# A change to a kernel

A Trainium2 kernel in raw Bass. Each change is traced through the code before it is run; then its result is given, and at the end why.

## The inputs

From the reference program:

~~~python
D_MODEL = 2048
BATCH = 1
SEQ = 512
DEPTH = 1
CHUNK = 64
HEAD_DIM = 64
EPS = 1e-5
A_Q_HEADS = 16
A_KV_HEADS = 4
A_GROUP = A_Q_HEADS // A_KV_HEADS
A_WINDOW = 128
A_PREV_CHUNKS = A_WINDOW // CHUNK - 1
A_WIDTH = A_Q_HEADS * HEAD_DIM
A_KV_WIDTH = A_KV_HEADS * HEAD_DIM
B_HEADS = 16
B_PREV_CHUNKS = 8
B_REL_CLIP = 256
B_WIDTH = B_HEADS * HEAD_DIM
IN_WIDTH = A_WIDTH + 2 * A_KV_WIDTH + 3 * B_WIDTH
D_FF = 4 * D_MODEL
NEG_INF = -1e30
kernel_name = "gated_chunk_hybrid_swa_relbias_encoder"
_drawn_inputs = setup_inputs
def setup_inputs(seed: int = 0) -> dict:
    key = jax.random.key(seed)
    ks = jax.random.split(key, 16)
    f32 = jnp.float32
    def w(k, shape, fan_in):
        return jax.random.normal(k, shape, f32) * (fan_in ** -0.5)
    return {
        "x": jax.random.normal(ks[0], (BATCH, SEQ, D_MODEL), f32),
        "norm_mix_g": 1.0 + 0.05 * jax.random.normal(ks[1], (DEPTH, D_MODEL), f32),
        "w_in": w(ks[2], (DEPTH, D_MODEL, IN_WIDTH), D_MODEL),
        "a_sinks": 0.5 * jax.random.normal(ks[3], (DEPTH, A_KV_HEADS, A_GROUP), f32),
        "b_rel_bias": 0.1 * jax.random.normal(ks[4], (DEPTH, B_HEADS, 2 * B_REL_CLIP + 1), f32),
        "w_branch_a": w(ks[5], (DEPTH, A_WIDTH, D_MODEL), A_WIDTH),
        "w_branch_b": w(ks[6], (DEPTH, B_WIDTH, D_MODEL), B_WIDTH),
        "w_gate": w(ks[7], (DEPTH, D_MODEL, 2 * D_MODEL), D_MODEL),
        "w_out": w(ks[8], (DEPTH, D_MODEL, D_MODEL), D_MODEL),
        "norm_mlp_g": 1.0 + 0.05 * jax.random.normal(ks[9], (DEPTH, D_MODEL), f32),
        "w_mlp_in": w(ks[10], (DEPTH, D_MODEL, D_FF), D_MODEL),
        "w_mlp_out": w(ks[11], (DEPTH, D_FF, D_MODEL), D_FF),
        "norm_final_g": 1.0 + 0.05 * jax.random.normal(ks[12], (D_MODEL,), f32),
    }
def setup_inputs(seed=0):
    import zlib
    import numpy as np
    out = dict(_drawn_inputs(seed))
    spreads = {}
    factors = {'norm_mix_g': 4.055, 'a_sinks': 52.776, 'b_rel_bias': 8.0, 'norm_mlp_g': 2.921}
    for name, (base, spread) in spreads.items():
        noise = np.random.default_rng([zlib.crc32(name.encode()), seed]).standard_normal(out[name].shape)
        drawn = base * np.exp(spread * noise) if base else spread * noise
        out[name] = __import__('jax').numpy.asarray(drawn.astype(out[name].dtype))
    for name, factor in factors.items():
        out[name] = (out[name] * factor).astype(out[name].dtype)
    return out
~~~

## The kernel

This version passes the check below. Parts that the changes do not touch are left out, as marked.

~~~python
from contextlib import ExitStack
import numpy as np
import concourse.bass as bass
from concourse import mybir
F32 = mybir.dt.float32
F32R = mybir.dt.float32r
ALU = mybir.AluOpType
ACT = mybir.ActivationFunctionType
AX = mybir.AxisListType
P = 128
D = 2048
SEQ = 512
CHUNK = 64
DH = 64
A_HEADS, A_KV, B_HEADS = 16, 4, 16
HEADS = A_HEADS + B_HEADS
A_WIDTH, A_KVW, B_WIDTH = A_HEADS * DH, A_KV * DH, B_HEADS * DH
REL = 256
D_FF = 4 * D
EPS = 1e-5
MASKED = -1e30
LOWEST = -3.0e38
KB = D // P
TT = SEQ // P
CB = 256
KU = 4
QC = 512
LAND, SPLIT = 4, 2
FC = D_FF // D
CB_CHUNK = D // CB
STRIP = 512
REL_ROW = 640
BLOCKS = ([("k", "a", 0), ("v", "a", 0), ("q", "a", 0), ("q", "a", 1), ("k", "b", 0), ("q", "a", 2),
# ... lines 34 to 40 left out
SCORES_AT = [13 + 2 * k for k in range(16)] + [46, 48, 51, 53, 56, 59, 62, 65, 68, 71, 74, 76, 78, 81, 83, 85]
TURN_AT = [n + 1 for n in SCORES_AT]
PV_AT = [n + 2 for n in SCORES_AT]
PV_AT[28] = 81
def block_no(kind, mixer, index):
    return BLOCKS.index((kind, mixer, index))
def ready_count(c):
    return sum(kind != "g" for kind, _, _ in BLOCKS[:c + 1])
def slot_of(mixer, g):
    return 1 if mixer == "a" else g % 2
def head_tiles(h):
    out, at = [], 0
    for t in range(TT):
        first = max(0, t - 1) if h < A_HEADS else 0
        n = (t - first + 1) * P
        if h < A_HEADS:
            bank, col = ((4, 0), (4, P), (5, 0), (5, 2 * P))[t]
        else:
            bank, col = ((4, 0), (4, P), (5, 0), (6, 0))[t]
        out.append((first, n, bank, col, at))
        at += n
    return out
def bank_end(h, t):
    tiles = head_tiles(h)
    return max(i for i in range(TT) if tiles[i][2] == tiles[t][2]) + 1
PV_BANK = 7
PROBS = sum(n for _, n, _, _, _ in head_tiles(HEADS - 1))
def build(nc, x, w_in, a_sinks, b_rel_bias, w_branch_a, w_branch_b, w_gate, w_out,
          w_mlp_in, w_mlp_out, norm_final_g, norm_gains, identity_in, alibi_in, out):
    rel_rows = nc.dram_tensor("rel_rows", (B_HEADS, REL_ROW), F32, kind="Internal").ap()
    x_tiles = x[0].rearrange("(t p) d -> p t d", p=P)
    out_tiles = out[0].rearrange("(t p) d -> p t d", p=P)
    def rows(w):
        return w[0].rearrange("(k p) n -> p k n", p=P)
    win, wga, wba, wbb = rows(w_in), rows(w_gate), rows(w_branch_a), rows(w_branch_b)
    wout, wup, wdown = rows(w_out), rows(w_mlp_in), rows(w_mlp_out)
    with ExitStack() as ctx:
        def sb(name, shape, dt=F32, into=ctx):
            return into.enter_context(nc.sbuf_tensor(name, shape, dt))
        def sem(name):
            return ctx.enter_context(nc.semaphore(name))
        bank = ctx.enter_context(nc.psum_tensor("bank", [P, 8, 512], F32))
        landing = sb("landing", [P, LAND, 1024])
        w_hi = sb("w_hi", [P, SPLIT, 1024], F32R)
        w_lo = sb("w_lo", [P, SPLIT, 1024], F32R)
        stream = sb("stream", [P, TT * D])
        xn_hi = sb("xn_hi", [P, KB, SEQ], F32R)
        xn_lo = sb("xn_lo", [P, KB, SEQ], F32R)
        side = sb("side", [P, 4096])
# ... lines 90 to 93 left out
        stat = sb("stat", [P, 6, TT])
# ... lines 95 to 112 left out
        at_hi = sb("at_hi", [P, KB, SEQ], F32R)
        at_lo = sb("at_lo", [P, KB, SEQ], F32R)
        gain_row = sb("gain_row", [P, D])
        x_tok = stream[:].rearrange("p (t d) -> p t d", t=TT)
# ... lines 117 to 125 left out
        def v_part(s, part):
            return v_parts[:, s, :, :, part * DH:(part + 1) * DH].rearrange("p t h d -> p (t h) d")
# ... lines 128 to 147 left out
        squared = sem("squared")
        others_squared = sem("others_squared")
        stat_step = sem("stat_step")
        var_ready = sem("var_ready")
        ones_ready = sem("ones_ready")
        root_ready = sem("root_ready")
        diagonal_ready = sem("diagonal_ready")
        row_made = sem("row_made")
        row_ready = sem("row_ready")
        turned = sem("turned")
        norm_hi = sem("norm_hi")
        norm_lo = sem("norm_lo")
        scaled_ready = sem("scaled_ready")
        unit_landed = [sem(f"unit_landed{s}") for s in range(LAND)]
        unit_hi = sem("unit_hi")
        unit_lo = sem("unit_lo")
        unit_used = sem("unit_used")
# ... lines 165 to 189 left out
        gain3_landed = sem("gain3_landed")
        tile_done = sem("tile_done")
        tile_added = sem("tile_added")
        relu_done = sem("relu_done")
        sq_done = sem("sq_done")
        hidden_hi = sem("hidden_hi")
        hidden_lo = sem("hidden_lo")
        final_ready = sem("final_ready")
        stored = sem("stored")
        B2 = UNITS1 // 4
        LOOP2, PER2 = 3, 6
        B2_END = B2 + LOOP2 * PER2
        B3 = B2_END + 2
        B4 = B3 + 8
        N_BLOCKS1 = len(BLOCKS)
        NBR = D // CB
        SQUARED_X = 4 * 2
        FIRST_PAIRS, PAIRS = (4, 6, 0, 2, 0, 2, 4, 6), (0, 2, 4, 6, 0, 2, 4, 6)
        ROUND = 4 * (TT - 1)
        SPREAD_BANK = 6
        def quad_of(phase3, q):
            return 4 * ((q + 1) % 2) if phase3 else 4 * (q % 2)
        def turned_bank(i, second):
            return quad_of(True, i // 4) + i % 4 if second else 2 + i % 6
        block = ctx.enter_context(nc.Block())
        @block.sync
        def _(sp):
            def load(b, u, src, width):
                s = u % LAND
                if not (isinstance(b, int) and b == 0):
                    sp.wait_ge(unit_lo, 4 * b + (u - LAND + 1))
                dst = landing[:, s, :].rearrange("p (k n) -> p k n", n=width)
                sp.dma_start(dst, src).then_inc(unit_landed[s], 16)
            def load_block(b, w, col, units=4):
                for u in range(units):
                    load(b, u, w[:, KU * u:KU * (u + 1), bass.ds(col, CB)], CB)
            def strip(h):
                if h >= 2:
                    sp.wait_ge(biased, TT * (h - 1))
                if h < A_HEADS:
                    sp.dma_start(strips[:, h % 2, 0:2 * P], alibi_in[h]).then_inc(strip_landed[h % 2], 16)
                else:
                    if h == A_HEADS:
                        sp.wait_ge(rel_stored, 16)
                    row = bass.AP(rel_rows.tensor, (h - A_HEADS) * REL_ROW, [[1, P], [1, STRIP]])
                    sp.dma_start(strips[:, h % 2, :], row).then_inc(strip_landed[h % 2], 16)
            def load_x(g):
                cols = slice(g * QC, (g + 1) * QC)
                sp.dma_start(x_tok[:, :, cols], x_tiles[:, :, cols]).then_inc(x_landed[g], 16)
# ... lines 239 to 259 left out
            def load_branches(b, nb):
                for u in range(2):
                    load(b, u, wba[:, KU * u:KU * (u + 1), bass.ds(nb * CB, CB)], CB)
                for u in range(2):
                    load(b, 2 + u, wbb[:, KU * u:KU * (u + 1), bass.ds(nb * CB, CB)], CB)
# ... lines 265 to 272 left out
            for q in range(4):
                for u in range(8):
                    cols = slice(q * QC, (q + 1) * QC)
                    load(B3 + 2 * q + u // 4, u % 4, wout[:, 2 * u:2 * u + 2, cols], QC)
                    if u == 5:
                        for r in ((0, 1) if q == 0 else (q + 1,) if q < 3 else ()):
                            if r < 2:
                                sp.wait_ge(merged, NBR)
                            else:
                                sp.wait_ge(tile_added, TT * (r - 1))
                            sp.dma_start(x_again[:, r % 2], x_tiles[:, :, r * QC:(r + 1) * QC])\
                                .then_inc(x2_landed[r % 2], 16)
            def load_up(b, col):
                for j in range(CB_CHUNK):
                    load_block(b + j, wup, col + j * CB)
            def load_down(b, k):
                for q in range(4):
                    for u in range(8):
                        load(b + 2 * q + u // 4, u % 4,
                             wdown[:, bass.ds(k + 2 * u, 2), q * QC:(q + 1) * QC], QC)
            load_up(B4, 0)
            sp.dma_start(gain_row[:], norm_final_g.rearrange("(o d) -> o d", o=1).partition_broadcast(P))\
                .then_inc(gain3_landed, 16)
            with sp.Fori(0, FC - 1) as f:
                load_down(f * 16 + (B4 + 8), f * KB)
                load_up(f * 16 + (B4 + 16), f * D + D)
            last = B4 + 16 * (FC - 1) + 8
            load_down(last, KB * (FC - 1))
            for u in range(8):
                load(last + 8 + u // 4, u % 4, wdown[:, KB * (FC - 1) + 2 * u:KB * (FC - 1) + 2 * u + 2, 3 * QC:], QC)
            for t in range(TT):
                for half in range(2):
                    sp.wait_ge(final_ready, 4 * t + 2 * half + 2)
                    cols = slice(half * D // 2, (half + 1) * D // 2)
                    sp.dma_start(out_tiles[:, t, cols], x_tok[:, t, cols]).then_inc(stored, 16)
            sp.wait_ge(stored, 16 * 2 * TT)
        @block.scalar
        def _(act):
            def split(b, u):
                s = u % SPLIT
                act.wait_ge(unit_landed[u % LAND], 16 * b + 16)
                if not (isinstance(b, int) and 4 * b + u < SPLIT):
                    act.wait_ge(unit_used, 4 * b + (u - SPLIT + 1))
                nc.scalar.activation(w_hi[:, s, :], landing[:, u % LAND, :], ACT.Copy).then_inc(unit_hi, 1)
            def norm_block(i, second, x_hi):
                act.wait_ge(turned, KB * second + i + 1)
                nc.scalar.activation(x_hi[:, i, :], bank[:, turned_bank(i, second), :], ACT.Copy,
                                     scale=gains[:, second, i:i + 1]).then_inc(norm_hi, 1)
            def roots(t0, t1, count):
                act.wait_ge(var_ready, count)
                nc.scalar.activation(stat[:, 2, t0:t1], stat[:, 1, t0:t1], ACT.Sqrt).then_inc(root_ready, 1)
            def rms_to_all(count):
                act.wait_ge(row_made, count)
                nc.scalar.activation(rms_row[:], bank[:, SPREAD_BANK, :], ACT.Copy).then_inc(row_ready, 1)
            def evacuate(c):
                kind, mixer, i = BLOCKS[c]
# ... lines 329 to 344 left out
            def exponentials(h):
                act.wait_ge(max_ready, h + 1)
                if h < A_HEADS:
                    nc.scalar.activation(sink_exp[:], neg_max[:], ACT.Exp, bias=sinks[:, h:h + 1])
                for t, (_, n, _, _, at) in enumerate(head_tiles(h)):
                    nc.scalar.activation(probs[:, at:at + n], probs[:, at:at + n], ACT.Exp,
                                         bias=neg_max[:, t:t + 1], accum_out=row_sum[:, t:t + 1])\
                        .then_inc(exp_done, 1)
            def turned_probs(h):
                for t, (first, n, bk, col, _) in enumerate(head_tiles(h)):
                    act.wait_ge(pt_done, TT * h + bank_end(h, t))
                    nc.scalar.activation(pt_hi[:, t, first * P:first * P + n], bank[:, bk, col:col + n], ACT.Copy)\
                        .then_inc(pt_hi_done, 1)
            def attended(h):
                act.wait_ge(pv_done, h + 1)
                o = (h % 2) * DH
                if h >= 2:
                    act.wait_ge(att_ready, h - 1)
                nc.scalar.activation(from_v_lo[o:o + DH, :], bank[DH:P, PV_BANK, :], ACT.Copy)\
                    .then_inc(att_lo, 1)
            def stage(n):
                if n in PV_AT:
                    attended(PV_AT.index(n))
                if n in SCORES_AT:
                    exponentials(SCORES_AT.index(n))
                if n in TURN_AT:
                    turned_probs(TURN_AT.index(n))
                if n % KU == 0:
                    evacuate(n // KU - 1)
# ... lines 374 to 404 left out
            def outputs_hi(groups):
                for g in groups:
                    if g == KB // 2 - 1:
                        act.wait_ge(att_ready, HEADS)
                    nc.scalar.activation(at_hi[:, 2 * g:2 * g + 2, :], feat[:, 2 * g:2 * g + 2, :], ACT.Copy)\
                        .then_inc(at_hi_done, 1)
# ... lines 411 to 415 left out
            def gates(s, m, nb):
                act.wait_ge(scaled_ready, 2 * nb + (m + 1 + N_BLOCKS1 - 4))
                nc.scalar.activation(gate[:, s, m], gate[:, s, m], ACT.Sigmoid).then_inc(gate_ready, 1)
# ... lines 419 to 438 left out
            def merged_part(nb):
                act.wait_ge(merged, nb + 1)
                nc.scalar.activation(xn_hi[:, 2 * nb:2 * nb + 2, :], feat[:, 2 * nb:2 * nb + 2, :], ACT.Copy)\
                    .then_inc(merged_hi, 1)
            merged_part(0)
            split(B2_END, 2)
            merged_part(1)
            split(B2_END, 3)
            merged_part(2)
            for u in range(4):
                split(B2_END + 1, u)
                merged_part(3 + u)
            def sum_squares(q, t):
                unused = at_lo[:, TT * q + t, :]
                nc.scalar.activation(unused, x_tok[:, t, q * QC:(q + 1) * QC], ACT.Square,
                                     accum_out=squares[:, t, q:q + 1]).then_inc(squared, 1)
            def out_quarter(b, first_tile, prev, extra=None):
                for u in range(8):
                    split(b + u // 4, u % 4)
                    if u == 1 and extra is not None:
                        extra()
                    if u == 2 and prev is not None:
                        for t in range(TT):
                            act.wait_ge(tile_added, first_tile + t + 1)
                            sum_squares(prev, t)
                    if u in (5, 6) and prev is not None:
                        for i in (0, 1):
                            norm_block(4 * prev + 2 * (u - 5) + i, 1, at_hi)
            def last_tiles(first_tile, t0, t1, count):
                for t in range(t0, t1):
                    act.wait_ge(tile_added, first_tile + 3 * TT + t + 1)
                    sum_squares(3, t)
                roots(t0, t1, count)
            out_quarter(B3, 0, None, lambda: merged_part(NBR - 1))
            for q in range(1, 4):
                out_quarter(B3 + 2 * q, TT * (q - 1), q - 1)
            split(B4, 0)
            split(B4, 1)
# ... lines 477 to 481 left out
            rms_to_all(2)
            def hidden(j, count):
                act.wait_ge(relu_done, count + 1)
                nc.scalar.activation(xn_hi[:, 2 * j:2 * j + 2, :].rearrange("p b n -> p (b n)"), relu_z, ACT.Square)\
                    .then_inc(hidden_hi, 1)
            def up(b, count, started):
                for j in range(1 if started else 0, CB_CHUNK):
                    for u in range(4):
                        split(b + j, u)
                        if u == 1 and j:
                            hidden(j - 1, count + (j - 1))
            def down(b, count):
                for q in range(4):
                    for u in range(8):
                        split(b + 2 * q + u // 4, u % 4)
                        if q == 0 and u == 1:
                            hidden(CB_CHUNK - 1, count + (CB_CHUNK - 1))
            up(B4, 0, True)
            with act.Fori(0, FC - 1) as f:
                down(f * 16 + (B4 + 8), f * CB_CHUNK)
                up(f * 16 + (B4 + 16), f * CB_CHUNK + CB_CHUNK, False)
            last = B4 + 16 * (FC - 1) + 8
            tiles_before = 4 * TT + 4 * TT * (FC - 1)
            for q in range(5):
                for u in range(8):
                    split(last + 2 * q + u // 4, u % 4)
                    if q == 0 and u == 1:
                        hidden(CB_CHUNK - 1, CB_CHUNK * FC - 1)
                    if 0 < q < 4 and u == 2:
                        for t in range(TT):
                            act.wait_ge(tile_added, tiles_before + TT * (q - 1) + t + 1)
                            sum_squares(q - 1, t)
                    if q == 4 and u == 2:
                        last_tiles(tiles_before, 0, 2, 3)
            last_tiles(tiles_before, 2, 4, 4)
        @block.vector
        def _(dve):
            steps = [0]
            def step(ins):
                steps[0] += 1
                ins.then_inc(stat_step, 1)
                dve.wait_ge(stat_step, steps[0])
            def split(b, u):
                s = u % SPLIT
                dve.wait_ge(unit_hi, 4 * b + (u + 1))
                nc.vector.tensor_tensor(w_lo[:, s, :], landing[:, u % LAND, :], w_hi[:, s, :].bitcast(F32),
                                        ALU.subtract).then_inc(unit_lo, 1)
            def inverse_rms(t0, t1, squares_count, roots_count):
                dve.wait_ge(squared, squares_count)
                total, v, root, r, a, c = (stat[:, k, t0:t1] for k in range(6))
                step(nc.vector.tensor_reduce(total, squares[:, t0:t1, :], AX.X, ALU.add))
                nc.vector.tensor_scalar(v, total, 1.0 / D, EPS, ALU.mult, ALU.add).then_inc(var_ready, 1)
                dve.wait_ge(root_ready, roots_count)
                step(nc.vector.reciprocal(r, root))
                step(nc.vector.tensor_tensor(a, r, r, ALU.mult))
                step(nc.vector.tensor_tensor(c, a, v, ALU.mult))
                step(nc.vector.tensor_scalar(a, c, -0.5, 1.5, ALU.mult, ALU.add))
                step(nc.vector.tensor_tensor(c, r, a, ALU.mult))
                return c
            def to_rows(t_inverse):
                shape = [P, TT, P]
                nc.vector.tensor_tensor(rms_diagonal, identity[:].unsqueeze(1).broadcast_to(shape),
                                        t_inverse.unsqueeze(2).broadcast_to(shape), ALU.mult)\
                    .then_inc(diagonal_ready, 1)
            def norm_block(i, second, x_hi, x_lo):
                dve.wait_ge(norm_hi, KB * second + i + 1)
                nc.vector.scalar_tensor_tensor(out=x_lo[:, i, :], in0=bank[:, turned_bank(i, second), :],
                                               scalar=gains[:, second, i:i + 1], in1=x_hi[:, i, :].bitcast(F32),
                                               op0=ALU.mult, op1=ALU.subtract).then_inc(norm_lo, 1)
            def by_token(blocks):
                return rms_row[:].unsqueeze(1).broadcast_to([P, blocks, SEQ])
            def scale(dst, t, g, inverse, gain, done):
                cols = slice(g * QC, (g + 1) * QC)
                nc.vector.scalar_tensor_tensor(out=dst[:, cols], in0=x_tok[:, t, cols], scalar=inverse,
                                               in1=gain[:, cols], op0=ALU.mult, op1=ALU.mult).then_inc(done, 1)
            def scale_block(c):
                kind, mixer, i = BLOCKS[c]
                dve.wait_ge(unit_used, KU * (c + 1))
                if c == 0:
                    dve.wait_ge(row_ready, 1)
                    dve.wait_ge(rel_stored, 16)
                pair = bank[:, 2 * (c % 2):2 * (c % 2) + 2, :]
                if ready_count(c - 1) and (kind != "g" or i == 1):
                    dve.wait_ge(proj_ready, ready_count(c - 1))
                if kind == "g":
                    ins = nc.vector.tensor_tensor(gate[:, i, "ab".index(mixer)], pair, by_token(2), ALU.mult)
                elif kind == "k":
                    ins = nc.vector.tensor_tensor(scaled[:, 0:2, :], pair, by_token(2), ALU.mult)
                elif kind == "v":
                    ins = nc.vector.tensor_tensor(
                        scaled[:, 0:2, :].rearrange("p b (t n) -> p (b t) n", t=2),
                        pair.rearrange("p b (t n) -> p (b t) n", t=2),
                        stat[:, 5, :].unsqueeze(2).broadcast_to([P, TT, CB]), ALU.mult)
                elif mixer == "b":
                    ins = nc.vector.scalar_tensor_tensor(out=scaled[:, 0:2, :], in0=pair, scalar=DH ** -0.5,
                                                         in1=by_token(2), op0=ALU.mult, op1=ALU.mult)
                else:
                    r = (i % 2) * DH
                    for hh in range(4):
                        src = bank[(hh % 2) * DH:(hh % 2 + 1) * DH, 2 * (c % 2) + hh // 2, :]
                        ins = nc.vector.scalar_tensor_tensor(
                            out=scaled[r:r + DH, hh, :], in0=src, scalar=DH ** -0.5,
                            in1=rms_row[r:r + DH, :], op0=ALU.mult, op1=ALU.mult)
                ins.then_inc(scaled_ready, 1)
            def block_lo(c):
                if BLOCKS[c][0] == "g":
                    return
                dve.wait_ge(proj_hi, ready_count(c))
                src, hi, lo = block_parts(c)
                nc.vector.tensor_tensor(lo, src, hi.bitcast(F32), ALU.subtract).then_inc(proj_ready, 1)
# ... lines 592 to 612 left out
            def attended(h):
                dve.wait_ge(att_lo, h + 1)
                o = (h % 2) * DH
                nc.vector.tensor_tensor(feat[o:o + DH, h // 2, :], bank[0:DH, PV_BANK, :],
                                        from_v_lo[o:o + DH, :], ALU.add).then_inc(att_ready, 1)
# ... lines 618 to 630 left out
            def turned_probs(h):
                for t, (first, n, bk, col, _) in enumerate(head_tiles(h)):
                    dve.wait_ge(pt_hi_done, TT * h + bank_end(h, t))
                    nc.vector.tensor_tensor(pt_lo[:, t, first * P:first * P + n], bank[:, bk, col:col + n],
                                            pt_hi[:, t, first * P:first * P + n].bitcast(F32), ALU.subtract)\
                        .then_inc(pt_lo_done, 1)
# ... lines 637 to 694 left out
            def scaled_a(b, s, nb):
                dve.wait_ge(unit_used, 4 * b + 2)
                dve.wait_ge(gate_ready, 2 * nb + 2)
                nc.vector.tensor_tensor(feat[:, bass.ds(2 * nb, 2), :], gate[:, s, 0], bank[:, 0:2, :], ALU.mult)\
                    .then_inc(branch_a, 1)
            def merge_b(b, s, nb):
                dve.wait_ge(unit_used, 4 * b + 4)
                nc.vector.tensor_tensor(gate[:, s, 1], gate[:, s, 1], bank[:, 2:4, :], ALU.mult)\
                    .then_inc(branch_b, 1)
                dve.wait_ge(branch_a, nb + 1)
                dve.wait_ge(branch_b, nb + 1)
                nc.vector.tensor_tensor(feat[:, bass.ds(2 * nb, 2), :], feat[:, bass.ds(2 * nb, 2), :],
                                        gate[:, s, 1], ALU.add).then_inc(merged, 1)
            def gate_logits(b, s, m, nb):
                dve.wait_ge(unit_used, 4 * b + 4)
                dve.wait_ge(merged, nb - 1)
                nc.vector.tensor_tensor(gate[:, s, m], bank[:, 2 * m:2 * m + 2, :], by_token(2), ALU.mult)\
                    .then_inc(scaled_ready, 1)
# ... lines 713 to 736 left out
            def merged_part(nb):
                dve.wait_ge(merged_hi, nb + 1)
                nc.vector.tensor_tensor(xn_lo[:, 2 * nb:2 * nb + 2, :], feat[:, 2 * nb:2 * nb + 2, :],
                                        xn_hi[:, 2 * nb:2 * nb + 2, :].bitcast(F32), ALU.subtract)\
                    .then_inc(merged_lo, 1)
# ... lines 742 to 754 left out
            def tile_complete(k, tiles, before, b):
                if k < tiles - 1:
                    dve.wait_ge(tile_done, before + (k + 1))
                else:
                    dve.wait_ge(unit_used, 4 * b + 8)
            def residual(q, t, before, b):
                tile_complete(t, TT, before, b)
                add_tile(q, t)
            def add_tile(q, t):
                dst = x_tok[:, t, q * QC:(q + 1) * QC]
                nc.vector.tensor_tensor(dst, dst, bank[:, quad_of(False, q) + t, :], ALU.add)\
                    .then_inc(tile_added, 1)
            def residual3(q):
                dve.wait_ge(x2_landed[q % 2], 16 * (q // 2 + 1))
                for t in range(TT):
                    tile_complete(t, TT, (TT - 1) * q, B3 + 2 * q)
                    nc.vector.tensor_tensor(x_tok[:, t, q * QC:(q + 1) * QC], x_again[:, q % 2, t, :],
                                            bank[:, quad_of(True, q) + t, :], ALU.add).then_inc(tile_added, 1)
# ... lines 773 to 793 left out
            def hidden(b, j, pair, count):
                dve.wait_ge(unit_used, 4 * b + 4)
                if j == 0:
                    dve.wait_ge(row_ready, 2)
                relu_pair, square_pair = (buf.rearrange("p (b n) -> p b n", b=2) for buf in (relu_z, relu_sq))
                nc.vector.scalar_tensor_tensor(out=relu_pair, in0=bank[:, pair:pair + 2, :], scalar=0.0,
                                               in1=by_token(2), op0=ALU.max, op1=ALU.mult).then_inc(relu_done, 1)
                dve.wait_ge(relu_done, count + 1)
                nc.vector.tensor_tensor(square_pair, relu_pair, relu_pair, ALU.mult).then_inc(sq_done, 1)
                dve.wait_ge(sq_done, count + 1)
                dve.wait_ge(hidden_hi, count + 1)
                nc.vector.tensor_tensor(xn_lo[:, 2 * j:2 * j + 2, :], square_pair,
                                        xn_hi[:, 2 * j:2 * j + 2, :].bitcast(F32), ALU.subtract)\
                    .then_inc(hidden_lo, 1)
            def up(b, count, started, before):
                for j in range(1 if started else 0, CB_CHUNK):
                    for u in range(4):
                        split(b + j, u)
                        if u == 1 and j:
                            hidden(b + j - 1, j - 1, (FIRST_PAIRS if started else PAIRS)[j - 1], count + (j - 1))
                        if u == 1 and not j and before is not None:
                            for t in range(TT):
                                residual(3, t, before + 3 * (TT - 1), b - 2)
            def down(b, count, before):
                for q in range(4):
                    for u in range(8):
                        split(b + 2 * q + u // 4, u % 4)
                        if q == 0 and u == 1:
                            hidden(b - 1, CB_CHUNK - 1, 6, count + (CB_CHUNK - 1))
                        if q > 0 and u == 1:
                            for t in range(TT):
                                residual(q - 1, t, before + (TT - 1) * (q - 1), b + 2 * (q - 1))
            up(B4, 0, True, None)
            with dve.Fori(0, FC - 1) as f:
                down(f * 16 + (B4 + 8), f * CB_CHUNK, f * ROUND + ROUND)
                up(f * 16 + (B4 + 16), f * CB_CHUNK + CB_CHUNK, False, f * ROUND + ROUND)
            last = B4 + 16 * (FC - 1) + 8
            before = ROUND * FC
            down(last, CB_CHUNK * (FC - 1), before)
            def finish(t, gs, c):
                for g in gs:
                    scale(x_tok[:, t, :], t, g, c, gain_row, final_ready)
            for u in range(8):
                split(last + 8 + u // 4, u % 4)
                if u == 1:
                    for t in (0, 1):
                        tile_complete(t, 2, before + 3 * (TT - 1), last + 6)
                        add_tile(3, t)
                if u == 2:
                    c = inverse_rms(0, 2, SQUARED_X + 16 + 14, 3)
                    dve.wait_ge(gain3_landed, 16)
                if u in (3, 4, 5, 6):
                    finish((u - 3) // 2, (0, 1) if u % 2 else (2, 3), c[:, (u - 3) // 2:(u - 3) // 2 + 1])
            for t in (2, 3):
                tile_complete(t - 2, 2, before + 3 * (TT - 1) + 1, last + 8)
                add_tile(3, t)
            c = inverse_rms(2, 4, SQUARED_X + 16 + 16, 4)
            for t in (2, 3):
                finish(t, range(4), c[:, t - 2:t - 1])
        @block.tensor
        def _(pe):
            def product(dst, a_hi, a_lo, b_hi, b_lo, start, stop, **kw):
                nc.tensor.matmul(dst, a_hi, b_hi, start=start, stop=False, **kw)
                nc.tensor.matmul(dst, a_hi, b_lo, start=False, stop=False, **kw)
                return nc.tensor.matmul(dst, a_lo, b_hi, start=False, stop=stop, **kw)
            def turn(i, second):
                for t in range(TT):
                    ins = nc.tensor.transpose(bank[:, turned_bank(i, second), t * P:(t + 1) * P],
                                              x_tok[:, t, i * P:(i + 1) * P], identity[:])
                ins.then_inc(turned, 1)
            def spread_rms(second):
                pe.wait_ge(ones_ready, second + 1)
                pe.wait_ge(diagonal_ready, second + 1)
                nc.tensor.matmul(bank[:, SPREAD_BANK, :], ones, rms_diagonal.rearrange("p t n -> p (t n)"),
                                 start=True, stop=True).then_inc(row_made, 1)
            def turn_x(i):
                if i == 0:
                    pe.wait_ge(x_start_landed, 16)
                elif i % 4 == 0 or i == 2:
                    pe.wait_ge(x_landed[i // 4], 16)
                if i >= 6:
                    pe.wait_ge(norm_lo, i - 5)
                turn(i, 0)
# ... lines 877 to 892 left out
            def features(b, u, pair, k0, first, last, x_hi, x_lo):
                pe.wait_ge(unit_lo, 4 * b + (u + 1))
                s = u % SPLIT
                wh = w_hi[:, s, :].rearrange("p (k n) -> p k n", n=CB)
                wl = w_lo[:, s, :].rearrange("p (k n) -> p k n", n=CB)
                for nb in range(2):
                    for k in range(KU):
                        cols = slice(nb * P, (nb + 1) * P)
                        ins = product(bank[:, pair + nb, :], wh[:, k, cols], wl[:, k, cols],
                                      x_hi[:, k0 + k, :], x_lo[:, k0 + k, :],
                                      first and k == 0, last and k == KU - 1)
                ins.then_inc(unit_used, 1)
# ... lines 905 to 934 left out
            def turn_probs(h):
                for t, (_, n, bk, col, at) in enumerate(head_tiles(h)):
                    pe.wait_ge(probs_ready, TT * h + t + 1)
                    for k in range(n // P):
                        ins = nc.tensor.transpose(bank[:, bk, col + k * P:col + (k + 1) * P],
                                                  probs[:, at + k * P:at + (k + 1) * P], identity[:])
                    ins.then_inc(pt_done, 1)
# ... lines 942 to 978 left out
            def branches(b, nb):
                pe.wait_ge(scaled_ready, 2 * nb + (N_BLOCKS1 - 1))
                for u in range(2):
                    pe.wait_ge(at_lo_done, 2 * u + 2)
                    features(b, u, 0, KU * u, u == 0, u == 1, at_hi, at_lo)
                pe.wait_ge(scaled_ready, 2 * nb + N_BLOCKS1)
                for u in range(2):
                    pe.wait_ge(at_lo_done, 2 * u + 6)
                    features(b, 2 + u, 2, KB // 2 + KU * u, u == 0, u == 1, at_hi, at_lo)
            def gate_block(b, pair, left):
                pe.wait_ge(branch_b if pair else branch_a, left)
                for u in range(4):
                    features(b, u, 2 * pair, KU * u, u == 0, u == 3, xn_hi, xn_lo)
# ... lines 992 to 999 left out
            pe.wait_ge(branch_a, NBR - 1)
            for u in range(2):
                features(B2_END + 1, u, 0, KU * u, u == 0, u == 1, at_hi, at_lo)
            pe.wait_ge(branch_b, NBR - 1)
            for u in range(2):
                features(B2_END + 1, 2 + u, 2, KB // 2 + KU * u, u == 0, u == 1, at_hi, at_lo)
            def quarter(b, first_bank, before, x_hi, x_lo, ready=None, tiles=range(TT), after=None):
                for u in range(8):
                    pe.wait_ge(unit_lo, 4 * b + (u + 1))
                    s = u % SPLIT
                    wh = w_hi[:, s, :].rearrange("p (k n) -> p k n", n=QC)
                    wl = w_lo[:, s, :].rearrange("p (k n) -> p k n", n=QC)
                    if ready is not None:
                        ready(u)
                    for k in range(2):
                        kb = 2 * u + k
                        for t in tiles:
                            if kb == 0:
                                before(t)
                            cols = slice(t * P, (t + 1) * P)
                            ins = product(bank[:, first_bank + t, :], x_hi[:, kb, cols], x_lo[:, kb, cols],
                                          wh[:, k, :], wl[:, k, :], kb == 0, kb == KB - 1)
                            if kb == KB - 1 and t != tiles[-1]:
                                ins.then_inc(tile_done, 1)
                    ins.then_inc(unit_used, 1)
                    if after is not None:
                        after(u)
            def before3(q):
                def wait(t):
                    if q == 0 and t == 0:
                        pe.wait_ge(att_ready, HEADS)
                    if q == 1 and t == 0:
                        pe.wait_ge(branch_b, NBR)
                    if q >= 2:
                        pe.wait_ge(norm_lo, KB + 4 * (q - 2) + t + 1)
                return wait
            def turn_quarter(q):
                pe.wait_ge(tile_added, TT * (q + 1))
                for i in range(4 * q, 4 * q + 4):
                    turn(i, 1)
# ... lines 1040 to 1053 left out
            def up(b, count, tiles):
                for j in range(0 if tiles is not None else 1, CB_CHUNK):
                    if tiles is None and j >= 4:
                        pe.wait_ge(relu_done, (3, 4, 1, 2)[j - 4])
                    elif j >= 4:
                        pe.wait_ge(relu_done, count + (j - 3))
                    elif tiles is not None:
                        pe.wait_ge(tile_added, tiles + 2 * TT + 2 * j + 2)
                    elif j == 1:
                        pe.wait_ge(row_ready, 2)
                    for u in range(4):
                        features(b + j, u, (PAIRS if tiles is not None else FIRST_PAIRS)[j], KU * u, u == 0, u == 3, at_hi, at_lo)
            def down(b, count, tiles, quarters=range(4)):
                for q in quarters:
                    def before(t, q=q):
                        if q < 2 and t % 2 == 0:
                            pe.wait_ge(relu_done, count + (5 + 2 * q + t // 2))
                        if q >= 2:
                            pe.wait_ge(tile_added, tiles + (TT * (q - 2) + t + 1))
                    def ready(u):
                        pe.wait_ge(hidden_lo, count + (u + 1))
                    quarter(b + 2 * q, quad_of(False, q), before, xn_hi, xn_lo, ready if q == 0 else None)
            up(B4, 0, None)
            with pe.Fori(0, FC - 1) as f:
                tiles = f * (4 * TT) + 4 * TT
                down(f * 16 + (B4 + 8), f * CB_CHUNK, tiles)
                up(f * 16 + (B4 + 16), f * CB_CHUNK + CB_CHUNK, tiles)
            last = B4 + 16 * (FC - 1) + 8
            down(last, CB_CHUNK * (FC - 1), 4 * TT * FC, range(3))
            def before_last(t):
                pe.wait_ge(tile_added, 4 * TT * FC + TT + t + 1)
            quarter(last + 6, quad_of(False, 3), before_last, xn_hi, xn_lo, None, (0, 1))
            quarter(last + 8, quad_of(False, 3), before_last, xn_hi, xn_lo, None, (2, 3))
def last_scores_before_q(mixer, i):
    if mixer == "a":
        return 4 * (i - 1) if i >= 2 else 0
    return A_HEADS if i == 0 else A_HEADS if i == 1 else A_HEADS + 4 * (i - 1)
_INS = ["x", "w_in", "a_sinks", "b_rel_bias", "w_branch_a", "w_branch_b", "w_gate",
        "w_out", "w_mlp_in", "w_mlp_out", "norm_final_g"]
def alibi_strips():
    slopes = (2.0 ** (-8.0 * np.arange(1, A_HEADS + 1) / A_HEADS)).astype(np.float32)
    r, v = np.arange(P)[:, None], np.arange(2 * P)[None, :]
    dist = np.abs(r + v - (P - 1)).astype(np.float32)
    key_chunk = (2 * P - 1 - v) // CHUNK
    query_chunk = 2 + r // CHUNK
    seen = (key_chunk <= query_chunk) & (key_chunk >= query_chunk - 1)
    return np.where(seen[None], -slopes[:, None, None] * dist[None], np.float32(MASKED)).astype(np.float32)
def kernel(**inputs):
# ... lines 1102 to 1108 left out
    for name in [*_INS, *others]:
        a = np.ascontiguousarray(others[name] if name in others else inputs[name])
        arrays[f"in_{name}"] = a
        args.append(nc.dram_tensor(f"in_{name}", a.shape, _mybir.dt.from_np(a.dtype), kind="ExternalInput").ap())
    args.append(nc.dram_tensor("out_0", (1, SEQ, D), F32, kind="ExternalOutput").ap())
# ... lines 1114 to 1117 left out
~~~

## The check

Each version is built for the chip and then run in the instruction-level simulator with its race detector on. The run must end, and the outputs must be finite and agree with the reference within bounds. A version can fail by a data race, a semaphore race, a deadlock, NaN or inf, wrong values, a read of memory that it has not written, or a refusal by the build. The simulator fills memory that was never written with NaN and refuses most reads of bytes that still belong to an earlier tile. The race detector takes semaphore waits and drains, with what follows from them, as order. Queue order serves between TensorE's matmuls and transposes, except in the row-tile case below; on another engine it does not order a compute instruction's write after an earlier compute instruction's read, whatever the distance. It also counts as data races, when nothing orders them, two engines on one PSUM bank and 32-partition quadrant, reads included; two matmuls from different row tiles of one tiling mode into one bank and quadrant; and two Pool instructions in which different Q7 cores both read or both write the same 16 partitions, the cores being counted from each operand's start partition. A wait on an engine's compute instruction covers its earlier compute instructions. Most reads of SBUF or PSUM bytes last written under another tensor's name are refused, padding included.

## Change 1, to the kernel above

~~~diff
--- before.py
+++ after.py
@@ -151,6 +151,8 @@
         var_ready = sem("var_ready")
         ones_ready = sem("ones_ready")
         root_ready = sem("root_ready")
+        inverse_ready = sem("inverse_ready")
+        gained = sem("gained")
         diagonal_ready = sem("diagonal_ready")
         row_made = sem("row_made")
         row_ready = sem("row_ready")
@@ -194,7 +196,8 @@
         sq_done = sem("sq_done")
         hidden_hi = sem("hidden_hi")
         hidden_lo = sem("hidden_lo")
-        final_ready = sem("final_ready")
+        left_ready = sem("left_ready")
+        right_ready = sem("right_ready")
         stored = sem("stored")
         B2 = UNITS1 // 4
         LOOP2, PER2 = 3, 6
@@ -205,8 +208,13 @@
         NBR = D // CB
         SQUARED_X = 4 * 2
         FIRST_PAIRS, PAIRS = (4, 6, 0, 2, 0, 2, 4, 6), (0, 2, 4, 6, 0, 2, 4, 6)
+        LAST_GROUPS = ((0, 2), (2, 3), (3, 4))
         ROUND = 4 * (TT - 1)
         SPREAD_BANK = 6
+        def split_slot(u, kept):
+            if kept:
+                return (buf[:, 2 * u:2 * u + 2, :].rearrange("p k n -> p (k n)") for buf in (at_hi, at_lo))
+            return w_hi[:, u % SPLIT, :], w_lo[:, u % SPLIT, :]
         def quad_of(phase3, q):
             return 4 * ((q + 1) % 2) if phase3 else 4 * (q % 2)
         def turned_bank(i, second):
@@ -298,22 +306,20 @@
                 load_up(f * 16 + (B4 + 16), f * D + D)
             last = B4 + 16 * (FC - 1) + 8
             load_down(last, KB * (FC - 1))
-            for u in range(8):
-                load(last + 8 + u // 4, u % 4, wdown[:, KB * (FC - 1) + 2 * u:KB * (FC - 1) + 2 * u + 2, 3 * QC:], QC)
             for t in range(TT):
-                for half in range(2):
-                    sp.wait_ge(final_ready, 4 * t + 2 * half + 2)
+                for half, ready in enumerate((left_ready, right_ready)):
+                    sp.wait_ge(ready, t + 1)
                     cols = slice(half * D // 2, (half + 1) * D // 2)
                     sp.dma_start(out_tiles[:, t, cols], x_tok[:, t, cols]).then_inc(stored, 16)
             sp.wait_ge(stored, 16 * 2 * TT)
         @block.scalar
         def _(act):
-            def split(b, u):
-                s = u % SPLIT
+            def split(b, u, kept=False):
                 act.wait_ge(unit_landed[u % LAND], 16 * b + 16)
                 if not (isinstance(b, int) and 4 * b + u < SPLIT):
                     act.wait_ge(unit_used, 4 * b + (u - SPLIT + 1))
-                nc.scalar.activation(w_hi[:, s, :], landing[:, u % LAND, :], ACT.Copy).then_inc(unit_hi, 1)
+                hi, _ = split_slot(u, kept)
+                nc.scalar.activation(hi, landing[:, u % LAND, :], ACT.Copy).then_inc(unit_hi, 1)
             def norm_block(i, second, x_hi):
                 act.wait_ge(turned, KB * second + i + 1)
                 nc.scalar.activation(x_hi[:, i, :], bank[:, turned_bank(i, second), :], ACT.Copy,
@@ -448,8 +454,12 @@
             for u in range(4):
                 split(B2_END + 1, u)
                 merged_part(3 + u)
-            def sum_squares(q, t):
+            def sum_squares(q, t, final=False):
                 unused = at_lo[:, TT * q + t, :]
+                if final:
+                    unused = side[:, 2048 + t * QC:2048 + (t + 1) * QC]
+                    if q:
+                        act.wait_ge(squared, SQUARED_X + 16 + TT * (q - 1) + t + 1)
                 nc.scalar.activation(unused, x_tok[:, t, q * QC:(q + 1) * QC], ACT.Square,
                                      accum_out=squares[:, t, q:q + 1]).then_inc(squared, 1)
             def out_quarter(b, first_tile, prev, extra=None):
@@ -464,10 +474,10 @@
                     if u in (5, 6) and prev is not None:
                         for i in (0, 1):
                             norm_block(4 * prev + 2 * (u - 5) + i, 1, at_hi)
-            def last_tiles(first_tile, t0, t1, count):
+            def last_tiles(first_tile, t0, t1, count, final=False):
                 for t in range(t0, t1):
                     act.wait_ge(tile_added, first_tile + 3 * TT + t + 1)
-                    sum_squares(3, t)
+                    sum_squares(3, t, final)
                 roots(t0, t1, count)
             out_quarter(B3, 0, None, lambda: merged_part(NBR - 1))
             for q in range(1, 4):
@@ -502,18 +512,22 @@
                 up(f * 16 + (B4 + 16), f * CB_CHUNK + CB_CHUNK, False)
             last = B4 + 16 * (FC - 1) + 8
             tiles_before = 4 * TT + 4 * TT * (FC - 1)
-            for q in range(5):
+            for q in range(4):
                 for u in range(8):
-                    split(last + 2 * q + u // 4, u % 4)
+                    split(last + 2 * q + u // 4, u if q == 3 else u % 4, q == 3)
                     if q == 0 and u == 1:
                         hidden(CB_CHUNK - 1, CB_CHUNK * FC - 1)
-                    if 0 < q < 4 and u == 2:
+                    if q > 0 and u == 2:
                         for t in range(TT):
                             act.wait_ge(tile_added, tiles_before + TT * (q - 1) + t + 1)
-                            sum_squares(q - 1, t)
-                    if q == 4 and u == 2:
-                        last_tiles(tiles_before, 0, 2, 3)
-            last_tiles(tiles_before, 2, 4, 4)
+                            sum_squares(q - 1, t, True)
+            for group, (t0, t1) in enumerate(LAST_GROUPS):
+                last_tiles(tiles_before, t0, t1, 3 + group, True)
+                act.wait_ge(inverse_ready, 3 + group)
+                act.wait_ge(gained, 3)
+                for t in range(t0, t1):
+                    left = x_tok[:, t, 0:D // 2]
+                    nc.scalar.activation(left, left, ACT.Copy, scale=stat[:, 5, t:t + 1]).then_inc(left_ready, 1)
         @block.vector
         def _(dve):
             steps = [0]
@@ -521,10 +535,10 @@
                 steps[0] += 1
                 ins.then_inc(stat_step, 1)
                 dve.wait_ge(stat_step, steps[0])
-            def split(b, u):
-                s = u % SPLIT
+            def split(b, u, kept=False):
                 dve.wait_ge(unit_hi, 4 * b + (u + 1))
-                nc.vector.tensor_tensor(w_lo[:, s, :], landing[:, u % LAND, :], w_hi[:, s, :].bitcast(F32),
+                hi, lo = split_slot(u, kept)
+                nc.vector.tensor_tensor(lo, landing[:, u % LAND, :], hi.bitcast(F32),
                                         ALU.subtract).then_inc(unit_lo, 1)
             def inverse_rms(t0, t1, squares_count, roots_count):
                 dve.wait_ge(squared, squares_count)
@@ -536,7 +550,8 @@
                 step(nc.vector.tensor_tensor(a, r, r, ALU.mult))
                 step(nc.vector.tensor_tensor(c, a, v, ALU.mult))
                 step(nc.vector.tensor_scalar(a, c, -0.5, 1.5, ALU.mult, ALU.add))
-                step(nc.vector.tensor_tensor(c, r, a, ALU.mult))
+                nc.vector.tensor_tensor(c, r, a, ALU.mult).then_inc(inverse_ready, 1)
+                dve.wait_ge(inverse_ready, roots_count)
                 return c
             def to_rows(t_inverse):
                 shape = [P, TT, P]
@@ -550,10 +565,6 @@
                                                op0=ALU.mult, op1=ALU.subtract).then_inc(norm_lo, 1)
             def by_token(blocks):
                 return rms_row[:].unsqueeze(1).broadcast_to([P, blocks, SEQ])
-            def scale(dst, t, g, inverse, gain, done):
-                cols = slice(g * QC, (g + 1) * QC)
-                nc.vector.scalar_tensor_tensor(out=dst[:, cols], in0=x_tok[:, t, cols], scalar=inverse,
-                                               in1=gain[:, cols], op0=ALU.mult, op1=ALU.mult).then_inc(done, 1)
             def scale_block(c):
                 kind, mixer, i = BLOCKS[c]
                 dve.wait_ge(unit_used, KU * (c + 1))
@@ -814,10 +825,18 @@
                         if u == 1 and not j and before is not None:
                             for t in range(TT):
                                 residual(3, t, before + 3 * (TT - 1), b - 2)
-            def down(b, count, before):
+            def times_gain(q):
+                dve.wait_ge(squared, SQUARED_X + 16 + TT * (q + 1))
+                h = x_tok[:, :, q * QC:(q + 1) * QC]
+                gain = gain_row[:, q * QC:(q + 1) * QC].unsqueeze(1).broadcast_to([P, TT, QC])
+                nc.vector.tensor_tensor(h, h, gain, ALU.mult).then_inc(gained, 1)
+            def down(b, count, before, final=False):
                 for q in range(4):
                     for u in range(8):
-                        split(b + 2 * q + u // 4, u % 4)
+                        kept = final and q == 3
+                        split(b + 2 * q + u // 4, u if kept else u % 4, kept)
+                        if final and q > 0 and u == 4:
+                            times_gain(q - 1)
                         if q == 0 and u == 1:
                             hidden(b - 1, CB_CHUNK - 1, 6, count + (CB_CHUNK - 1))
                         if q > 0 and u == 1:
@@ -829,27 +848,24 @@
                 up(f * 16 + (B4 + 16), f * CB_CHUNK + CB_CHUNK, False, f * ROUND + ROUND)
             last = B4 + 16 * (FC - 1) + 8
             before = ROUND * FC
-            down(last, CB_CHUNK * (FC - 1), before)
-            def finish(t, gs, c):
-                for g in gs:
-                    scale(x_tok[:, t, :], t, g, c, gain_row, final_ready)
-            for u in range(8):
-                split(last + 8 + u // 4, u % 4)
-                if u == 1:
-                    for t in (0, 1):
-                        tile_complete(t, 2, before + 3 * (TT - 1), last + 6)
-                        add_tile(3, t)
-                if u == 2:
-                    c = inverse_rms(0, 2, SQUARED_X + 16 + 14, 3)
-                    dve.wait_ge(gain3_landed, 16)
-                if u in (3, 4, 5, 6):
-                    finish((u - 3) // 2, (0, 1) if u % 2 else (2, 3), c[:, (u - 3) // 2:(u - 3) // 2 + 1])
-            for t in (2, 3):
-                tile_complete(t - 2, 2, before + 3 * (TT - 1) + 1, last + 8)
-                add_tile(3, t)
-            c = inverse_rms(2, 4, SQUARED_X + 16 + 16, 4)
-            for t in (2, 3):
-                finish(t, range(4), c[:, t - 2:t - 1])
+            dve.wait_ge(gain3_landed, 16)
+            down(last, CB_CHUNK * (FC - 1), before, True)
+            for group, (t0, t1) in enumerate(LAST_GROUPS):
+                for t in range(t0, t1):
+                    if group == 0 and t == t1 - 1:
+                        dve.wait_ge(unit_used, 4 * (last + 8))
+                    else:
+                        dve.wait_ge(tile_done, before + 3 * (TT - 1) + (t + 1 if group == 0 else group + 1))
+                    add_tile(3, t)
+                inverse_rms(t0, t1, SQUARED_X + 16 + 12 + t1, 3 + group)
+                for t in range(t0, t1):
+                    c = stat[:, 5, t:t + 1]
+                    if t == 0:
+                        dve.wait_ge(gained, 3)
+                    nc.vector.tensor_scalar(x_tok[:, t, D // 2:3 * QC], x_tok[:, t, D // 2:3 * QC], c, None, ALU.mult)
+                    nc.vector.scalar_tensor_tensor(out=x_tok[:, t, 3 * QC:], in0=x_tok[:, t, 3 * QC:], scalar=c,
+                                                   in1=gain_row[:, 3 * QC:], op0=ALU.mult, op1=ALU.mult)\
+                        .then_inc(right_ready, 1)
         @block.tensor
         def _(pe):
             def product(dst, a_hi, a_lo, b_hi, b_lo, start, stop, **kw):
@@ -1003,12 +1019,10 @@
             pe.wait_ge(branch_b, NBR - 1)
             for u in range(2):
                 features(B2_END + 1, 2 + u, 2, KB // 2 + KU * u, u == 0, u == 1, at_hi, at_lo)
-            def quarter(b, first_bank, before, x_hi, x_lo, ready=None, tiles=range(TT), after=None):
+            def quarter(b, first_bank, before, x_hi, x_lo, ready=None, tiles=range(TT), after=None, kept=False):
                 for u in range(8):
                     pe.wait_ge(unit_lo, 4 * b + (u + 1))
-                    s = u % SPLIT
-                    wh = w_hi[:, s, :].rearrange("p (k n) -> p k n", n=QC)
-                    wl = w_lo[:, s, :].rearrange("p (k n) -> p k n", n=QC)
+                    wh, wl = (part.rearrange("p (k n) -> p k n", n=QC) for part in split_slot(u, kept))
                     if ready is not None:
                         ready(u)
                     for k in range(2):
@@ -1082,8 +1096,14 @@
             down(last, CB_CHUNK * (FC - 1), 4 * TT * FC, range(3))
             def before_last(t):
                 pe.wait_ge(tile_added, 4 * TT * FC + TT + t + 1)
-            quarter(last + 6, quad_of(False, 3), before_last, xn_hi, xn_lo, None, (0, 1))
-            quarter(last + 8, quad_of(False, 3), before_last, xn_hi, xn_lo, None, (2, 3))
+            quarter(last + 6, quad_of(False, 3), before_last, xn_hi, xn_lo, None, (0, 1), kept=True)
+            for t in (2, 3):
+                before_last(t)
+                for kb in range(KB):
+                    ins = product(bank[:, quad_of(False, 3) + t, :], xn_hi[:, kb, t * P:(t + 1) * P],
+                                  xn_lo[:, kb, t * P:(t + 1) * P], at_hi[:, kb, :], at_lo[:, kb, :],
+                                  kb == 0, kb == KB - 1)
+                ins.then_inc(tile_done, 1)
 def last_scores_before_q(mixer, i):
     if mixer == "a":
         return 4 * (i - 1) if i >= 2 else 0
~~~

### Trace

1. Hunks in diff order.
 - New semaphores `inverse_ready` and `gained`. `final_ready` becomes `left_ready` and `right_ready`.
 - New `LAST_GROUPS` ((0,2),(2,3),(3,4)), and `split_slot(u, kept)`, which gives blocks 2u and 2u+1 of `at_hi`/`at_lo`, or `w_hi`/`w_lo` slot u % 2.
 - SP: the eight extra loads at `last + 8` go. Output DMAs wait on `left_ready` and `right_ready`.
 - ACT: `split` takes `kept`. The final `sum_squares` writes `side[:, 2048:4096]` and waits `squared`. The last loop has four quarters. The left halves of `x_tok` are scaled on ACT.
 - DVE: `split` takes `kept`. The last op of `inverse_rms` increments `inverse_ready`. `scale` and `finish` go, `times_gain` comes, and a new tail works per group.
 - PE: `quarter` takes `kept`. Tiles 2 and 3 run as loops over the kept weights, with `tile_done` increments.

2. Layout of kept weights. A unit is 2 × 512 = 1024 words. `at_hi[:, 2*u:2*u+2, :]` is 2 × 512, so u = 0 takes blocks 0,1, u = 4 takes 8,9 and u = 7 takes 14,15. PE's later `at_hi[:, kb, :]` with kb = 2u + k is the same data. The dtype F32R matches `w_hi`, and `hi.bitcast(F32)` acts on an access pattern as before. Unpacking the generator gives (hi, lo). The layout agrees.

3. Can ACT overwrite `at_hi` while PE's last `up` reads it? At q = 3, u = 0, b = last + 6, ACT waits `unit_used` >= 4(last+6) − 1. All `up` units precede `last`, so the reads are over. DVE's write of `at_lo` follows `unit_hi`, hence the same wait. Closed by `act.wait_ge(unit_used, 4 * b + (u - SPLIT + 1))`.

4. Do the unit counters still agree in the kept quarter? The convention is one increment per unit and four units per block number, so unit j of the last quarter has the value 4(last+6) + j + 1 once done. SP loads with `load(b + 2 * q + u // 4, u % 4, ...)`, which keeps it. PE's `quarter(last + 6, ...)` waits `unit_lo` >= 4(last+6) + (u + 1), with b fixed and u from 0 to 7, which keeps it too.
 ACT calls `split(last + 2 * q + u // 4, u if q == 3 else u % 4, q == 3)`. At q = 3 the block number advances by u // 4 and u is also left unreduced.
 - u = 0: b = last + 6, wait `unit_used` >= 4·last + 23.
 - u = 3: b = last + 6, wait `unit_used` >= 4·last + 24 + 2 = 4·last + 26.
 - u = 4: b = last + 7, u = 4. `unit_landed[0]` >= 16(last+7) + 16 is right because of u % LAND. Then `unit_used` >= 4(last+7) + (4 − 2 + 1) = 4·last + 31.
 The consistent value for this unit would be 4·last + 27. Four units are counted twice.

5. Can `unit_used` reach 4·last + 31 before ACT issues that split? Units 0 to 3 of the quarter bring it to 4(last+6) + 4 = 4·last + 28. PE at u = 4 waits `unit_lo` >= 4(last+6) + 5 = 4·last + 29. `unit_lo` is incremented only by DVE's `split`, and four splits of this quarter leave it at 4·last + 28. The fifth DVE split waits on `unit_hi`, which ACT raises only after its blocked wait. PE, DVE and ACT therefore wait on each other, whatever the timing.

6. Is DVE's own wait satisfiable? `split(b + 2 * q + u // 4, u if kept else u % 4, kept)` at u = 4 waits `unit_hi` >= 4(last+7) + 5 = 4·last + 33. The whole kernel holds only 4(last+8) = 4·last + 32 units, since the loads at `last + 8` are removed. This wait could never be met, even if ACT got through. At u = 7 it would ask for 4·last + 36. The two findings are independent.

7. Does anything stop the run earlier? Before the stall, `times_gain(0)` at q = 1, u = 4 waits `squared` >= 8 + 16 + 4. ACT issues those four squares at u = 2, before its split of u = 3, so the count arrives. ACT's squares waited on `tile_added`, so that wait also orders DVE's earlier `add_tile` writes before the in-place multiply. `gain_row` is guarded by `dve.wait_ge(gain3_landed, 16)` before `down`. q = 2 repeats the pattern with 32.

8. New writes to `side`. ACT's first square of q = 0 goes to columns 2048 and up after `tile_added`, which DVE gives after its last `hidden`, itself after `hidden_hi`. Earlier relu reads are therefore over, wherever the left-out views lie in `side`. For q = 1, t = 0 the wait is `squared` >= 25, which is the write of q = 0, t = 0. The repeated writes are ordered by that line.

9. `inverse_rms`: the former final calls had counts 3 and 4, so two earlier calls raise `inverse_ready` to 2. Groups wait for 3, 4 and 5, matching `var_ready` and `root_ready`. `normalise` is partly left out, but nothing printed contradicts this count. The replaced `step` still has a completion wait, so the reader of `c` is covered.

10. Tail, were it reached. `tile_done` stands at before + 9 after three quarters. Tile 0 makes +10, tiles 2 and 3 make +11 and +12, and tile 1 is covered by `unit_used` >= 4(last+8). PE writes banks 4 to 7, each before DVE's wait to read it. ACT scales columns 0:1024 after `gained` >= 3 while DVE takes 1024:2048, disjoint ranges. `right_ready` on the second DVE op covers the preceding `tensor_scalar`. No further fault appears here.

11. The certain fault is the doubled block offset: ACT waits for `unit_used` 4·last + 31 with only 4·last + 28 available, and DVE asks for `unit_hi` beyond its total. It is met on every schedule, before the tail and the remaining output DMAs. The accesses leading up to it are ordered by the waits above. The forecast is a hang in the fourth quarter of the last `down`.

Verdict before the run: it deadlocks (chance of passing: 2 in 100).

### Result

The version deadlocked.

~~~text
DeadlockException: Deadlock detected!
simulate(): machine quiescent with 53 timeline(s) still parked — deadlock:
  core 0 I-1284: parked on SemWait { wait: SyncWait { sync_type: semaphore, id: 166, ant_name: Some("left_ready"), wait_mode: sem_ge_imm, wait_value: Some(1), wait_reg: None }, receive_overhead_ns: 0 }
  core 0 I-14925: parked on SemWait { wait: SyncWait { sync_type: semaphore, id: 130, ant_name: Some("unit_lo"), wait_mode: sem_ge_imm, wait_value: Some(453), wait_reg: None }, receive_overhead_ns: 29 }
~~~

## Trying a fix

Steps 4 to 6 found this. With `last` = 106, `unit_lo` 453 is PE's wait at u = 4, one above 452; `left_ready` 1 is SP's first output wait. ACT asks for 455. The counter terms need `u % LAND`, while b stays advanced for `unit_landed` and u stays whole for `split_slot`.

~~~diff
--- before.py
+++ after.py
@@ -318,5 +318,5 @@
                 act.wait_ge(unit_landed[u % LAND], 16 * b + 16)
                 if not (isinstance(b, int) and 4 * b + u < SPLIT):
-                    act.wait_ge(unit_used, 4 * b + (u - SPLIT + 1))
+                    act.wait_ge(unit_used, 4 * b + (u % LAND - SPLIT + 1))
                 hi, _ = split_slot(u, kept)
                 nc.scalar.activation(hi, landing[:, u % LAND, :], ACT.Copy).then_inc(unit_hi, 1)
@@ -537,5 +537,5 @@
                 dve.wait_ge(stat_step, steps[0])
             def split(b, u, kept=False):
-                dve.wait_ge(unit_hi, 4 * b + (u + 1))
+                dve.wait_ge(unit_hi, 4 * b + (u % LAND + 1))
                 hi, lo = split_slot(u, kept)
                 nc.vector.tensor_tensor(lo, landing[:, u % LAND, :], hi.bitcast(F32),
~~~

At u = 4 ACT now waits for `unit_used` 451, which PE reaches, and DVE for `unit_hi` 453, which this split raises. At u = 7 DVE asks for 456, the full total. Printed calls outside the kept quarter have u below 4 and keep their values. The tail now runs for the first time; its printed counts and ranges agree, but the left-out views of `side` and earlier `inverse_rms` calls could hide a second fault. Chance of passing: 87 in 100.

The patched version passed the check.

The run confirms that the two patched waits clear the deadlock and that the tail passes the check; the patched version was not run on a chip. The patch cures the fault: both counts now rise by one per unit. It adds no order beyond that and gives up neither the kept weights nor any overlap. Neither hunk was run alone. The forecast's worry about left-out lines was only a risk, and no second fault showed.

## Why change 1 failed

The rule comes from the code: block number and unit together must count each unit once. Before the change every printed call of `split` passed u below 4, in step with its block number, which the loops of eight units had already advanced by `u // 4`. The slot came from `u % SPLIT`, so reducing u cost nothing.

The same waits could not be met on a chip, which would hang; the failing version was not run on hardware.

The trace in hindsight. Steps 4 and 5 decided it, and step 6 added the DVE wait; these steps hold. The value for ACT comes from the code, since its parked entry is not printed. Step 6's wait beyond the total is gone from the patched version, whose last `unit_hi` wait equals the total of 456. Step 9 rests on left-out calls of `inverse_rms` for the two earlier `inverse_ready` increments (the name `normalise` stands in no printed line), and step 8 on left-out views of `side`; the pass of the patched version, which keeps these lines, settles both for the checker.

To carry over. When one index serves both for semaphore counts and for a storage slot, and a change widens the slot range, recompute each wait at the first index past the old modulus (here u = 4) and compare the last wait with the total number of increments.
